# A change to a kernel

A Trainium2 kernel in Tile. Each change is traced through the code before it is run; then its result is given, and at the end why.

## The inputs

From the reference program:

~~~python
D_MODEL = 1024
BATCH = 1
SEQ = 128
DEPTH = 2
DEC_BATCH = 1
DEC_SEQ = 256
PAST_LEN = 128
GRID_W = 64
ROPE_BASE = 10000.0
CONV_W = 512
CONV_K = 31
DIFF_HEADS = 4
DIFF_HD = 64
DIFF_W = DIFF_HEADS * 2 * DIFF_HD
MLA_HEADS = 8
MLA_NOPE = 64
MLA_ROPE = 32
MLA_QK = MLA_NOPE + MLA_ROPE
MLA_V = 64
MLA_Q_RANK = 384
MLA_KV_RANK = 256
MLA_W = MLA_HEADS * MLA_V
N_BRANCH = 3
D_FF = 4 * D_MODEL
IN_COLS = 2 * CONV_W + 3 * DIFF_W + MLA_Q_RANK + MLA_KV_RANK + MLA_ROPE + N_BRANCH * D_MODEL
Q_BLOCK = 128
EPS = 1e-6
kernel_name = 'hybrid_diffusion_conformer_diffattn_mla_step'
_first_inputs = setup_inputs
_narrow_inputs = setup_inputs
~~~

The reference program's inputs, by name, type and shape:

~~~text
x_prompt: float32 [1, 128, 1024]
x_sample: float32 [1, 256, 1024]
cache_diff_k: float32 [1, 2, 128, 4, 128]
cache_diff_v: float32 [1, 2, 128, 4, 128]
cache_mla_ckv: float32 [1, 2, 128, 256]
cache_mla_kpe: float32 [1, 2, 128, 32]
c: float32 [1, 1024]
c_ctx: float32 [1024]
mod_w: float32 [2, 1024, 6144]
mod_b: float32 [2, 6144]
norm1_g: float32 [2, 1024]
w_in: float32 [2, 1024, 6304]
conv_dw: float32 [2, 31, 512]
conv_b: float32 [2, 512]
conv_norm_g: float32 [2, 512]
w_conv_out: float32 [2, 512, 1024]
diff_q_norm: float32 [2, 64]
diff_k_norm: float32 [2, 64]
diff_lambda: float32 [2, 4, 64]
diff_subln: float32 [2, 128]
w_diff_out: float32 [2, 512, 1024]
mla_q_a_norm: float32 [2, 384]
mla_kv_a_norm: float32 [2, 256]
w_uq: float32 [2, 384, 768]
w_ukv: float32 [2, 256, 1024]
mla_q_norm: float32 [2, 96]
mla_k_norm: float32 [2, 96]
w_mla_out: float32 [2, 512, 1024]
w_out: float32 [2, 1024, 1024]
norm2_g: float32 [2, 1024]
w_up: float32 [2, 1024, 4096]
w_down: float32 [2, 4096, 1024]
~~~

## The kernel

This version passes the check below. Parts that the changes do not touch are left out, as marked.

~~~python
import math
from contextlib import ExitStack
import numpy as np
import concourse.bacc as bacc
import concourse.bass as bass
import concourse.tile as tile
from concourse import mybir
from concourse.bass_utils import run_bass_kernel_spmd
from concourse.masks import make_identity
F32 = mybir.dt.float32
F32R = mybir.dt.float32r
I32 = mybir.dt.int32
BF16 = mybir.dt.bfloat16
AF = mybir.ActivationFunctionType
ALU = mybir.AluOpType
AX = mybir.AxisListType
PSUM = bass.MemoryType.PSUM
P = 128
D = 1024
KD = 8
L = 2
NP = 128
NS = 256
T = NP + NS
NT = 3
NK = 512
CB = 4
CK = 31
PAD = 15
UW = PAD + NP + PAD + NS + PAD
ZW = UW - 2 * PAD
ZSEG = ((0, 0, NP), (NP + PAD, NP, NS))
ZTOK = (0, NP + PAD, 2 * NP + PAD)
DH = 4
MH = 8
FB = 32
EPS = 1e-6
GRID_W = 64
SEGS = ((0, NP, 0), (NP, T, 1))
PV = {}
# ... lines 41 to 45 left out
PVW = _o
ROW = {}
# ... lines 48 to 51 left out
ROWW = _o
RT = {"dc": (0, 64), "dsn": (64, 128), "mc": (128, 160), "msn": (160, 192)}
RTW = 192
AB = 3
MODS = ((0, 1, 8, 8), (2, 2, 1, 4), (3, 1, 8, 8))
def weight_pieces():
    out = []
    def add(key, name, l, nkb, cols, per):
        for i, k0 in enumerate(range(0, nkb, per)):
            out.append(((l, *key, i), name, l, range(k0, min(k0 + per, nkb)), cols))
    def r(a, n):
        return list(range(a, a + n))
    def mod(l, s):
        for p in range(MODS[s][3]):
            a = MODS[s][0] * D + MODS[s][1] * p * P
            add(("mod", s, p), "mod_w", l, KD, r(a, P) + r(a + MODS[s][2] * P, P), 4)
    mod(0, 0)
    for l in range(L):
        for i in range(1 if l == 0 else AB):
# ... lines 71 to 88 left out
        if l == 0:
            mod(0, 2)
            mod(0, 1)
        for i in range(4):
            add(("g", 0, i), "w_in", l, KD, r(3232 + 256 * i, 256), 4)
# ... lines 94 to 96 left out
        for f in range(2):
            for i in range(8):
                add(("up", f, i), "w_up", l, KD, r(2048 * f + 256 * i, 256), 4)
            for i in range(4):
                for j, k0 in enumerate(range(16 * f, 16 * f + 16, 4)):
                    out.append(((l, "dn", f, i, j), "w_down", l, range(k0, k0 + 4), r(256 * i, 256)))
    return out
PIECES = weight_pieces()
WOFF = {}
_o = 0
for _k, _n, _l, _kb, _c in PIECES:
    WOFF[_k] = (_o, len(_kb), len(_c))
    _o += P * len(_kb) * len(_c)
WLEN = _o
PIECE = 1024
W = {"rm": 9, "rx": 8.5, "c0": 3.5, "c1": 2, "qh": 2, "mh": 5.5, "qT": 12.5, "kT": 20, "s0": 3.5, "s": 4.5, "t": 3, "od": 9, "mq": 7.5, "mk": 11.5, "ms": 7.5, "mt": 0.5, "ma": 2, "bc": 11}
ENGINES = {mybir.EngineType.PE, mybir.EngineType.Activation, mybir.EngineType.DVE}
SLOT = {"ot": 848, "z": 400, "tmp": 400, "tmpA": 400, "x": 512}
AHEAD = 400
SLOTS = {"h": 16, "z": 5, "ot": 1, "o": 12, "cq": 10, "G": 15, "tmp": 4, "tmpA": 3, "e": 3, "eT": 2, "x": 16}
PBANKS = {"mm": 3, "sc": 2, "tw": 1, "ta": 1, "av": 1}
TE = T + 2
class Body:
    def __init__(self, ctx, tc, t):
        self.tc, self.nc, self.t = tc, tc.nc, t
        self.V, self.A, self.E = self.nc.vector, self.nc.scalar, self.nc.tensor
        self.ctx = ctx
        self.n = 0
        self.todo, self.flags = [], set()
        self.cp = ctx.enter_context(tc.tile_pool(name="cp", bufs=1))
        self.wp = ctx.enter_context(tc.tile_pool(name="wp", bufs=1))
        self.hp = ctx.enter_context(tc.tile_pool(name="hp", bufs=1))
        self.dp = ctx.enter_context(tc.tile_pool(name="dp", bufs=1, space=bass.MemoryType.DRAM))
        self.ps = ctx.enter_context(tc.tile_pool(name="ps", bufs=1, space=PSUM))
    def nm(self, s):
        self.n += 1
        return f"{s}_{self.n}"
    def tl(self, pool, shape, tag, bufs=1, dt=F32):
        return pool.tile(shape, dt, tag=tag, name=self.nm(tag), bufs=bufs)
    def slot(self, tag, w=T, dt=F32):
        t = (self.xp if tag == "x" else self.hp).tile([P, SLOT.get(tag, T)], dt, tag=tag, name=self.nm(tag), bufs=SLOTS[tag])
        return t[:, :w]
    def psum(self, tag):
        return self.ps.tile([P, 512], F32, tag=tag, name=self.nm(tag),
                            bufs=PBANKS[tag])
    def raw(self, key, pool=None):
        off, nk, nc_ = WOFF[key]
        w = self.tl(pool or self.wp, [P, PIECE], "wr", 8 if pool else 4)
        with self.tc.high_priority(AHEAD):
            self.nc.sync.dma_start(
                out=w[:, : nk * nc_],
                in_=self.t["wts"][off : off + P * nk * nc_].rearrange("(p n) -> p n", p=P),
            )
        return w, nk, nc_
    def piece(self, key):
        return self.split(self.raw(key))
    def split(self, raw):
        w, nk, nc_ = raw
        n = nk * nc_
        hi = self.tl(self.wp, [P, PIECE], "wh", 4, F32R)
        lo = self.tl(self.wp, [P, PIECE], "wl", 3, F32R)
        with self.tc.high_priority(AHEAD):
            self.A.copy(hi[:, :n], w[:, :n])
            self.V.tensor_tensor(lo[:, :n], w[:, :n], hi[:, :n].bitcast(F32), ALU.subtract)
        return (hi[:, :n].rearrange("p (k c) -> p k c", k=nk),
                lo[:, :n].rearrange("p (k c) -> p k c", k=nk))
    def passes(self, ps, ah, al, bh, bl, start, stop):
        self.E.matmul(ps, ah, bh, start=start, stop=False)
        self.E.matmul(ps, ah, bl, start=False, stop=False)
        self.E.matmul(ps, al, bh, start=False, stop=stop)
    def fm(self, pss, keys, act, n=T, first=True, last=True):
        k0, nk = 0, len(act)
        for key in keys:
            hi, lo = self.piece(key)
            kn = hi.shape[1]
            for j, k in ((j, k) for j in range(len(pss)) for k in range(kn)):
                c = slice(j * P, j * P + P)
                ah, al = act[k0 + k]
                self.passes(pss[j][:, :n], hi[:, k, c], lo[:, k, c], ah, al, first and k0 + k == 0, last and k0 + k == nk - 1)
                yield 1
            k0 += kn
    def fm2(self, pss, keys, act, n=T):
        m = len(keys[0])
        per = len(act) // m
        for i in range(m):
            for ps, key in zip(pss, keys):
                yield from self.fm(ps, [key[i]], act[per * i : per * i + per], n, first=i == 0, last=i == m - 1)
    def tm(self, pss, n, keys, acts):
        k0, nk = 0, len(acts[0])
        for key in keys:
            hi, lo = self.piece(key)
            kn = hi.shape[1]
            for ps, act in zip(pss, acts):
                for k in range(kn):
                    ah, al = act[k0 + k]
                    self.passes(ps[:, :n], ah, al, hi[:, k, :], lo[:, k, :], k0 + k == 0, k0 + k == nk - 1)
                    yield n / T
            k0 += kn
    def after(self, n, f):
        self.todo.append([n, f])
    def tick(self, w):
        for e in self.todo:
            e[0] -= w
        while self.todo and self.todo[0][0] <= 0:
            self.todo.pop(0)[1]()
    def weave(self, main, *sides):
        st = [[g, 0, None] for g in sides]
        def step(e):
            if e[2] and e[2] not in self.flags:
                return False
            d = next(e[0], StopIteration)
            if d is StopIteration:
                st.remove(e)
            else:
                e[2] = d if isinstance(d, str) else None
                e[1] = 0 if e[2] else e[1] + d
            return True
        for w in main:
            if isinstance(w, str):
                while w not in self.flags:
                    assert any([step(e) for e in list(st)]), (w, [e[2] for e in st])
                continue
            self.tick(w)
            for e in list(st):
# ... lines 221 to 228 left out
    def finish(g):
        try:
            while True:
                next(g)
        except StopIteration as e:
            return e.value
    @staticmethod
    def tok(act, tt):
        s = slice(tt * P, tt * P + P)
        return [(h[:, s], l[:, s]) for h, l in act]
    def rsqrt(self, v, n):
        V = self.V
# ... lines 241 to 244 left out
        V.tensor_scalar(h, v.bitcast(I32), 1, None, op0=ALU.logical_shift_right)
# ... lines 246 to 255 left out
    def rstd_bc(self, acc, toks, ahead=0):
        V = self.V
        st = self.psum("tw")
        for i, o in enumerate(toks):
            self.E.matmul(st[:, i : i + 1], acc[:, o : o + P], self.ones[:, :1], start=True, stop=True)
        v = self.tl(self.hp, [P, 4], "nwv", 2)
        dg = self.slot("tmp")
        with self.tc.high_priority(ahead):
            V.tensor_scalar(v[:, :NT], st[:, :NT], EPS, None, op0=ALU.add)
            y = self.rsqrt(v[:, :NT], NT)
            for i in range(NT):
                self.link = V.tensor_scalar(dg[:, i * P : (i + 1) * P], self.ident, y[:, i : i + 1], None,
                                            op0=ALU.mult)
        yield W["bc"]
        bc = self.psum("tw")
        self.E.matmul(bc[:, :T], self.ones, dg, start=True, stop=True)
        yield 1
        return bc
    def square_acc(self, acc, src, scale, first, w=T, tag="tmp"):
        if first:
            self.A.activation(acc[:, :w], src, AF.Square, scale=scale)
        else:
            s = self.slot(tag, ZW)
            self.A.activation(s[:, :w], src, AF.Square, scale=scale)
            self.V.tensor_tensor(acc[:, :w], acc[:, :w], s[:, :w], ALU.add)
    def hl(self, tag="h", w=T):
        return self.slot(tag, w, F32R), self.slot(tag, w, F32R)
    @staticmethod
    def mod_cols(s, p):
        a, d = MODS[s][0] * KD + MODS[s][1] * p, MODS[s][2]
        return slice(a, a + d + 1, d)
    def mod_unit(self, l, s, p, pool=None):
        V, E = self.V, self.E
        ps = self.psum("mm" if pool is None or p % 2 else "av")
        for h in range(2):
            w, _, n = self.raw((l, "mod", s, p, h), pool)
            for j in range(4):
                E.matmul(ps[32 * j : 32 * j + 32, :256], self.cond[:, 4 * h + j, :], w[:, j * 256 : j * 256 + 256],
                         start=h == 0, stop=h == 1, tile_position=(0, 32 * j))
        m = self.tl(pool, [P, 256], "m", 5) if pool else self.slot("tmpA", 256)
        self.A.copy(m, ps[:, :256])
        def rest():
            pt = self.psum("tw")
            for i in range(2):
                E.transpose(pt[:, i * P : i * P + P], m[:, i * P : i * P + P], self.ident)
            t = self.tl(self.cp, [P, 2, 2], "modt", 2)
            V.tensor_reduce(t, pt[:, : 2 * P].rearrange("p (i j c) -> p i c j", i=2, j=4)[:, :, 0:2, :], AX.X, ALU.add)
            b = self.mod_cols(s, p)
            o = PV["modb"][0]
            V.tensor_tensor(self.modT[l][:, b, :], t, self.pv[l][:, o + b.start : o + b.stop : b.step]
                            .unsqueeze(2).to_broadcast([P, 2, 2]), ALU.add)
        if pool:
            return rest
        self.after(4, rest)
    def mod_block(self, l, b):
        V = self.V
        w = self.tl(self.xp, [P, D], "wm", 2)
        with self.tc.high_priority(AHEAD):
            self.nc.sync.dma_start(out=w, in_=self.t["modwT"][l, b * P : b * P + P, :])
        for c in range(2):
            j = self.slot("ot", 512).bitcast(BF16)
            V.scalar_tensor_tensor(j, w, 0.5, self.srow[:, c, :], ALU.mult, ALU.mult,
                                   accum_out=self.modT[l][:, b, c : c + 1])
        V.tensor_scalar(self.modT[l][:, b, :], self.modT[l][:, b, :],
                        self.pv[l][:, PV["modb"][0] + b : PV["modb"][0] + b + 1], None, op0=ALU.add)
    def scale_vec(self, l, blk, gname):
        a = self.tl(self.cp, [P, KD, 2], "scv", 2)
        g = self.pv[l][:, PV[gname][0] : PV[gname][1]]
        self.V.scalar_tensor_tensor(a, self.modT[l][:, blk : blk + KD, :], 1.0,
                                    g.unsqueeze(2).to_broadcast([P, KD, 2]), ALU.add, ALU.mult)
        return a
    def norm_consts(self, l, gname, sh, sc):
        self.na = self.scale_vec(l, sc, gname)
        self.nb = self.modT[l][:, sh : sh + KD, :]
    def ahead(self, b):
        V, A = self.V, self.A
        t = self.slot("tmp", TE)
        for s, e, c in SEGS:
            V.tensor_scalar(t[:, s:e], self.x[b][:, s:e], self.na[:, b, c : c + 1], None, op0=ALU.mult)
        V.tensor_copy(t[:, T:TE], self.nb[:, b, :])
        hi, lo = self.hl("x", TE)
        A.copy(hi, t)
        V.tensor_tensor(lo, t, hi.bitcast(F32), ALU.subtract)
        return hi, lo
    def norm_block(self, b, bc):
        g = self.norm_steps(b, bc)
        next(g)
        return next(g)
    def norm_steps(self, b, bc):
        hi, lo = self.hl()
        t = self.slot("tmpA")
        for s, e, c in SEGS:
            self.V.scalar_tensor_tensor(t[:, s:e], self.x[b][:, s:e], self.na[:, b, c : c + 1],
                                        bc[:, s:e], ALU.mult, ALU.mult)
            self.A.activation(hi[:, s:e], t[:, s:e], AF.Identity, bias=self.nb[:, b, c : c + 1], scale=1.0)
        yield
        for s, e, c in SEGS:
            self.V.scalar_tensor_tensor(lo[:, s:e], t[:, s:e], self.nb[:, b, c : c + 1], hi[:, s:e].bitcast(F32),
                                        ALU.add, ALU.subtract)
        yield hi, lo
    def rstd_sb(self, r, n):
        self.flags.discard("rstd")
        yield n
        bc = yield from self.rstd_bc(self.acc, (0, P, 2 * P), AHEAD)
        with self.tc.high_priority(AHEAD):
            self.A.copy(r, bc[:, :T])
        self.flags.add("rstd")
    def g_tile(self):
        return self.slot("G")
    def residual(self, l, ps, b, gate, ahead, sq):
        x = self.x[b]
        for s, e, c in SEGS:
            self.V.scalar_tensor_tensor(x[:, s:e], ps[:, s:e], self.modT[l][:, gate + b, c : c + 1],
                                        x[:, s:e], ALU.mult, ALU.add)
        if ahead:
            self.ah.append(self.ahead(b))
        if sq:
            if b == 0:
                self.acc = self.slot("z", ZW)
            self.square_acc(self.acc, x, 1.0 / 32.0, b == 0)
    def setup(self):
        nc, t, V = self.nc, self.t, self.V
        sp = ExitStack()
        self.sp = sp.enter_context(self.tc.tile_pool(name="sp", bufs=1))
        self.sp_close = sp.close
        craw = self.tl(self.cp, [P, KD, 2], "craw")
        self.cond = self.tl(self.cp, [P, KD, 32], "cond")
        th = self.tl(self.cp, [P, KD, 2], "cth")
        with self.tc.high_priority(1 << 16):
            nc.scalar.dma_start(out=craw, in_=t["cond"])
            V.memset(self.cond, 0.0)
            self.A.activation(th, craw, AF.Tanh, scale=0.5)
            V.tensor_scalar(th, th, 0.5, 0.5, op0=ALU.mult, op1=ALU.add)
            V.tensor_tensor(self.cond[:, :, 0:2], th, craw, ALU.mult)
        self.pv, self.modT = [], []
        for l in range(L):
            pv = self.tl(self.cp, [P, PVW], f"pv{l}")
            if l == 0:
                nc.gpsimd.dma_start(out=pv, in_=t["pv"][l])
            self.pv.append(pv)
            self.modT.append(self.tl(self.cp, [P, 48, 2], f"modT{l}"))
        self.x = [self.slot("G") for _ in range(KD)]
        self.xd = self.dp.tile([P, KD, T], F32, name="xd")
        self.ident = self.tl(self.cp, [P, P], "ident")
        make_identity(nc, self.ident)
# ... lines 401 to 405 left out
    def cond_rows(self):
        self.srow = self.tl(self.xp, [P, 2, D], "srow")
        self.nc.gpsimd.dma_start(out=self.srow, in_=self.t["condrow"].partition_broadcast(P))
        for c in range(2):
            for i in range(0, D, 256):
                th = self.slot("tmp", 256)
                v = self.srow[:, c, i : i + 256]
                self.A.activation(th, v, AF.Tanh, scale=0.5)
                self.V.scalar_tensor_tensor(v, th, 1.0, v, ALU.add, ALU.mult)
    def load_row(self, l, queue):
        self.rowt = self.tl(self.cp, [P, ROWW], "row")
        queue.dma_start(out=self.rowt, in_=self.t["row"][l].partition_broadcast(P))
    def consts(self):
        q = self.nc.sync
        q.dma_start(out=self.rt, in_=self.t["rope"])
        self.load_row(0, q)
        q.dma_start(out=self.pv[1], in_=self.t["pv"][1])
    def layer_consts(self, l):
        V, nc = self.V, self.nc
        row = self.rowt
        def r(n):
            return row[:, ROW[n][0] : ROW[n][1]]
# ... lines 428 to 452 left out
        self.neglam = self.tl(self.cp, [P, 1], "neglam")
        V.tensor_tensor(self.neglam, s[:, 1:2], s[:, 0:1], ALU.subtract)
        V.tensor_scalar(self.neglam, self.neglam, -li, None, op0=ALU.add)
        self.sub = self.tl(self.cp, [P, 1], "sub")
# ... lines 457 to 464 left out
    def rope(self, x, tab, n, w):
        V = self.V
        cg, sg = tab
        q = w // 4
        def half(a, k):
            return a.rearrange("p n (a h j) -> p n a h j", a=2, h=2)[:, :, :, k, :]
        for i in range(2):
            tm = self.slot("tmp", n * w).rearrange("p (n w) -> p n w", n=n)
            for h in range(2):
                V.tensor_tensor(half(tm, h), half(x[:, i], 1 - h),
# ... lines 475 to 477 left out
            V.tensor_tensor(x[:, i], x[:, i], tm, ALU.add)
    def sumsq(self, dst, src, scale, n, d, tag="tmp"):
        s = self.slot(tag, ZW)[:, : n * d].rearrange("p (n d) -> p n d", d=d)
        self.A.activation(s, src, AF.Square, scale=scale)
        self.V.tensor_reduce(dst, s, AX.X, ALU.add)
    def qkv(self, l, h, c):
        V, A, t = self.V, self.A, self.t
# ... lines 485 to 489 left out
        for i in range(3):
# ... lines 491 to 500 left out
            for tt, ps in enumerate(pss):
                if i == 2:
                    A.copy(v[:, tt, :], ps[:, :256])
                    if e:
                        V.tensor_copy(self.pe[:, tt, :], ps[:, 256:288])
                    continue
                A.copy(xs[:, tt, :], ps[:, :256])
                self.sumsq(ss[:, 4 * tt : 4 * tt + 4], xs[:, tt, :].rearrange("p (n d) -> p n d", d=64), 0.125, 4, 64)
            if i == 2:
                self.nc.scalar.dma_start(out=t["nv"][l][:, cs], in_=v[:, 0, :])
                self.flags.add(f"v{c}")
                continue
            V.tensor_scalar(ss, ss, EPS, None, op0=ALU.add)
            y = self.rsqrt(ss, NT * 4)
# ... lines 515 to 528 left out
    def qkv_T(self, l, c):
        A, E = self.A, self.E
        d = self.d[c]
        for i in range(2):
# ... lines 533 to 540 left out
            for hh in range(2):
# ... lines 542 to 544 left out
                if i == 0:
                    a, b = PV["dq"]
                    A.activation(dst[:, hh, 0:P], pt[:, 0:P], AF.Identity, scale=self.pv[l][:, a:b])
                    A.copy(dst[:, hh, P:T], pt[:, P:T])
                else:
                    A.copy(dst[:, hh, 0:T], pt[:, :T])
                yield W["qh"]
        self.flags.add(f"kT{c}")
    def cproj(self, l, h):
        V, A = self.V, self.A
        self.accq = self.slot("z", ZW)
        self.acck = self.slot("z", ZW)
        self.cq, self.hold = [], []
        for i in range(3):
            pss = [self.psum("mm") for _ in range(2 if i < 2 else 1)]
            yield from self.fm(pss, [(l, "c", i, k) for k in range(len(pss))], h)
            for j, ps in enumerate(pss):
                b = 2 * i + j
                if b < 3:
                    hi = self.slot("cq", T, F32R)
                    lo = self.slot("cq", T, F32R)
                    g = self.pv[l][:, PV["qa"][0] + b : PV["qa"][0] + b + 1]
                    A.activation(hi, ps[:, :T], AF.Identity, scale=g)
                    V.scalar_tensor_tensor(lo, ps[:, :T], g, hi.bitcast(F32), ALU.mult, ALU.subtract)
                    self.cq.append((hi, lo))
                    self.square_acc(self.accq, ps[:, :T], 384 ** -0.5, b == 0)
                else:
                    x = self.slot("z")
                    A.copy(x, ps[:, :T])
                    self.hold.append(x)
                    self.square_acc(self.acck, x, 1.0 / 16.0, b == 3)
        self.flags.add("c")
    def cproj_norms(self, l):
        V, A, E, t = self.V, self.A, self.E, self.t
# ... lines 579 to 581 left out
        for i in range(NT):
            E.matmul(st[:, i : i + 1], self.accq[:, i * P : i * P + P], self.ones[:, :1], start=True, stop=True)
        self.cqe = self.tl(self.ap, [P, NT], "cqe", 1)
        V.tensor_scalar(self.cqe, st[:, :NT], EPS, EPS, op0=ALU.add, op1=ALU.mult)
        self.flags.add("cqe")
        yield W["c1"]
        bc = yield from self.rstd_bc(self.acck, (0, P, 2 * P))
        cc = self.slot("tmp", 256).rearrange("p (b t) -> p b t", b=2)
        self.nc.sync.dma_start(out=cc, in_=t["cckvT"][l])
        ch = self.tl(self.ap, [P, 2, P], "cch", 1, F32R)
        cl = self.tl(self.ap, [P, 2, P], "ccl", 1, F32R)
        A.copy(ch, cc)
        V.tensor_tensor(cl, cc, ch.bitcast(F32), ALU.subtract)
        self.ckc = [(ch[:, b, :], cl[:, b, :]) for b in range(2)]
        self.ckv = []
        for b in range(2):
            x = self.hold[b]
            g = self.pv[l][:, PV["kva"][0] + b : PV["kva"][0] + b + 1]
            V.scalar_tensor_tensor(x, x, g, bc[:, :T], ALU.mult, ALU.mult)
            self.nc.scalar.dma_start(out=t["nckv"][l][:, b, :], in_=x[:, 0:P])
            hi = self.slot("cq", T, F32R)
            lo = self.slot("cq", T, F32R)
            A.copy(hi, x)
            V.tensor_tensor(lo, x, hi.bitcast(F32), ALU.subtract)
            self.ckv.append((hi, lo))
        yield 4
        kss = self.tl(self.ap, [P, 4], "kss", 1)
        pe = self.pe
        self.nc.scalar.dma_start(out=t["npe"][l], in_=pe[:, 0, :])
        sq = self.slot("tmp", P).rearrange("p (t d) -> p t d", t=4)
        V.tensor_tensor(sq, pe, pe, ALU.mult)
        V.tensor_reduce(kss, sq, AX.X, ALU.add)
# ... lines 614 to 622 left out
    def softmax2(self, q, k, tt, k0, n, scale, s1):
        V, A, E = self.V, self.A, self.E
# ... lines 625 to 627 left out
        if n <= 256 and q[0].shape[0] > 64:
            sc = self.psum("sc")
            parts = [sc[:, c * n : c * n + n] for c in range(2)]
            for c in range(2):
                E.matmul(parts[c], q[c][:, qs], k[c][:, ks], start=True, stop=True)
            V.tensor_reduce(nm, sc[:, : 2 * n].rearrange("p (c k) -> p c k", c=2), AX.X, ALU.max, negate=True)
        else:
            parts = []
            for c in range(2):
                sc = self.psum("sc")
                E.matmul(sc[:, :n], q[c][:, qs], k[c][:, ks], start=True, stop=True)
                V.tensor_reduce(nm[:, c : c + 1], sc[:, :n], AX.X, ALU.max, negate=True)
                parts.append(sc[:, :n])
        V.tensor_tensor(nm, nm, scale, ALU.mult)
        es = []
        for c in range(2):
            e = self.slot("e")
            A.activation(e[:, :n], parts[c], AF.Exp, bias=nm[:, c : c + 1], scale=scale[:, c : c + 1],
                         accum_out=s1[:, c : c + 1])
            es.append(e)
        return es
    def weightsT(self, e, n):
        pt = self.psum("ta")
        for j in range(0, n, P):
            self.E.transpose(pt[:, j : j + P], e[:, j : j + P], self.ident)
        eT = self.slot("eT")
        self.A.copy(eT[:, :n], pt[:, :n])
        return eT
    def to_fm(self, o, gain):
        V, A, E = self.V, self.A, self.E
        pt = self.psum("ta")
        for tt in range(NT):
            E.transpose(pt[:, tt * P : tt * P + P], o[:, tt, :], self.ident)
        hi = self.slot("o", T, F32R)
        lo = self.slot("o", T, F32R)
        A.activation(hi, pt[:, :T], AF.Identity, scale=gain)
        V.scalar_tensor_tensor(lo, pt[:, :T], gain, hi.bitcast(F32), ALU.mult, ALU.subtract)
        return hi, lo
    def diff_attention(self, c):
        V, A, E = self.V, self.A, self.E
# ... lines 668 to 689 left out
        for i, (tt, hd) in enumerate(units):
            nxt = scores(*units[i + 1]) if i + 1 < len(units) else None
            yield W["s"]
            k0, n = (0, P) if tt == 0 else (P, T)
# ... lines 694 to 701 left out
            if hd == 0:
                continue
            s1 = st[tt]
            a3 = av[:, :256].rearrange("p (h e) -> p h e", h=2)
            A.copy(o[:, :, tt, :], a3)
            m2 = ms[:, 2 * tt : 2 * tt + 2]
            self.sumsq(m2, o[:, :, tt, :], P ** -0.5, 2, P, "tmpA")
# ... lines 709 to 721 left out
        for k in range(2):
            self.od.append(self.to_fm(o[:, k], self.sub))
            yield 2
        self.flags.add(f"od{c}")
    def mla_q(self, l, g):
        V, A = self.V, self.A
# ... lines 728 to 731 left out
        pss = [self.psum("mm") for _ in range(NT)]
        yield from self.tm(pss, 384, [(l, "uq", g, 0), (l, "uq", g, 1)], [self.tok(self.cq, tt) for tt in range(NT)])
        yield "cqe"
        for tt, ps in enumerate(pss):
            A.copy(xs[:, tt, :], ps[:, :384])
            s4 = ss[:, 4 * tt : 4 * tt + 4]
            self.sumsq(s4, xs[:, tt, :].rearrange("p (n d) -> p n d", d=96), 96 ** -0.5, 4, 96)
# ... lines 739 to 748 left out
    def mla_kv(self, l, g):
        V, A = self.V, self.A
        yield "ckv"
        hi, lo = self.piece((l, "ukv", g, 0))
        vm = self.tl(self.ap, [P, 4, 256], "v", 3)
        ks = []
        for pr in range(2):
# ... lines 756 to 759 left out
            for i in range(2):
                tt = 2 * pr + i
                ps = self.psum("mm")
                act = self.tok(self.ckv, tt) if tt < NT else self.ckc
                for k in range(2):
                    self.passes(ps, *act[k], hi[:, k, :], lo[:, k, :], k == 0, k == 1)
                    yield 1.3
                p4 = ps.rearrange("p (n d) -> p n d", d=128)
                A.copy(kr[:, i, :, 0:64], p4[:, :, 0:64])
                A.copy(vm[:, tt, :].rearrange("p (n d) -> p n d", d=64), p4[:, :, 64:128])
                s4 = ss[:, 4 * i : 4 * i + 4]
                self.sumsq(s4, kr[:, i, :, 0:64], 96 ** -0.5, 4, 64)
# ... lines 772 to 775 left out
            V.tensor_tensor(kr[:, :, :, 64:96], self.kpe[:, 2 * pr : 2 * pr + 2, :].unsqueeze(2).to_broadcast([P, 2, 4, 32]),
                            y.rearrange("p (i n) -> p i n", i=2).unsqueeze(3).to_broadcast([P, 2, 4, 32]), ALU.mult)
            ks.append(kr)
        self.m[g].update(ks=ks, vm=vm)
        self.flags.add(f"mk{g}")
    def mla_T(self, l, g):
        A, E = self.A, self.E
# ... lines 783 to 800 left out
        for pr in range(2):
            kT = self.tl(self.ap, [P, 2, NK], "kT", 3)
            for i in range(2):
# ... lines 804 to 809 left out
                yield W["mh"]
            m["pairs"].append((qs[pr], kT))
        self.flags.add(f"mkT{g}")
    def mla_attention(self, g):
        V, A, E = self.V, self.A, self.E
        yield f"mkT{g}"
        pairs, vm, qsc = (self.m[g][n] for n in ("pairs", "vm", "qsc"))
        for pr, (qT, kT) in enumerate(pairs):
            for tt in range(NT):
# ... lines 819 to 828 left out
                for i in range(2):
                    eT.append(self.weightsT(es[i], n))
                    yield W["mt"] if i == 0 else W["ma"]
                if tt == 0:
# ... lines 833 to 842 left out
            hi, lo = self.slot("o", T, F32R), self.slot("o", T, F32R)
            A.copy(hi, av[:, :T])
            V.tensor_tensor(lo, av[:, :T], hi.bitcast(F32), ALU.subtract)
            self.om.append((hi, lo))
            self.flags.add(f"m{2 * g + pr}")
            yield 0.5
        self.flags.add(f"om{g}")
    def conv_in(self, l, b, act, rstd=None):
        V, A = self.V, self.A
        n = T if rstd is None else TE
        tag = "sc" if rstd is not None and b == 1 else "mm"
        pg, pa = self.psum(tag), self.psum(tag)
        yield from self.fm((pg, pa), [(l, "u", b, 0), (l, "u", b, 1)], act, n)
        if rstd is not None:
            yield "rstd"
        self.conv_gate(b, pg, pa, rstd)
    def conv_gate(self, b, pg, pa, rstd=None):
        V, A = self.V, self.A
        th = self.slot("tmp")
        if rstd is None:
            A.activation(th, pg[:, :T], AF.Tanh, scale=0.5)
        else:
            bias = self.tl(self.cp, [P, 4], "ubias")
            V.tensor_scalar(bias[:, 0:2], pg[:, T:TE], 0.5, None, op0=ALU.mult)
            V.tensor_tensor(th, pg[:, :T], rstd, ALU.mult)
            for s, e, c in SEGS:
                A.activation(th[:, s:e], th[:, s:e], AF.Tanh, scale=0.5, bias=bias[:, c : c + 1])
        if rstd is not None:
            V.tensor_copy(bias[:, 2:4], pa[:, T:TE])
            V.tensor_scalar(th, th, 1.0, None, op0=ALU.add)
            av = self.slot("tmp")
            V.tensor_tensor(av, pa[:, :T], rstd, ALU.mult)
        for (z0, s, n), (_, _, c) in zip(ZSEG, SEGS):
            u = self.u[:, b, PAD + z0 : PAD + z0 + n]
            if rstd is None:
                V.scalar_tensor_tensor(u, th[:, s : s + n], 1.0, pa[:, s : s + n], ALU.add, ALU.mult)
            else:
                V.scalar_tensor_tensor(u, av[:, s : s + n], bias[:, 2 + c : 3 + c], th[:, s : s + n], ALU.add, ALU.mult)
    def conv(self, l):
        z = [self.slot("z", ZW) for _ in range(CB)]
        cb = PV["cb"][0]
        acc = self.slot("z", ZW)
        for b in range(CB):
            self.V.tensor_scalar(z[b], self.u[:, b, 0:ZW], self.dw[:, b * CK : b * CK + 1],
                                 self.pv[l][:, cb + b : cb + b + 1], op0=ALU.mult, op1=ALU.add)
            for k in range(1, CK):
                self.V.scalar_tensor_tensor(z[b], self.u[:, b, k : k + ZW],
                                            self.dw[:, b * CK + k : b * CK + k + 1], z[b], ALU.mult, ALU.add)
            self.square_acc(acc, z[b], 512 ** -0.5, b == 0, ZW, "tmpA")
        self.z, self.zacc = z, acc
    def conv_norm(self):
        V, A = self.V, self.A
        yield "z"
        bc = yield from self.rstd_bc(self.zacc, ZTOK)
        for b in range(CB):
            ch = self.slot("cq", T, F32R)
            cl = self.slot("cq", T, F32R)
            g = self.cgh[:, b : b + 1]
            zr = self.slot("tmp", ZW)
            th = self.slot("tmp", ZW)
            for z0, s, n in ZSEG:
                V.tensor_tensor(zr[:, s : s + n], self.z[b][:, z0 : z0 + n], bc[:, s : s + n], ALU.mult)
            A.activation(th[:, :T], zr[:, :T], AF.Tanh, scale=g)
            V.scalar_tensor_tensor(zr[:, :T], th[:, :T], 1.0, zr[:, :T], ALU.add, ALU.mult)
            A.activation(ch, zr[:, :T], AF.Identity, scale=g)
            V.scalar_tensor_tensor(cl, zr[:, :T], g, ch.bitcast(F32), ALU.mult, ALU.subtract)
            self.oc.append((ch, cl))
            yield 0
        self.flags.add("oc")
    def gate(self, l, br, i, h):
        out = []
        pss = [self.psum("mm") for _ in range(2)]
        yield from self.fm(pss, [(l, "g", br, i, 0), (l, "g", br, i, 1)], h)
        for ps in pss:
            g = self.g_tile()
            self.A.activation(g, ps[:, :T], AF.Tanh, scale=0.5)
            out.append(g)
        return out
    def branch_out(self, l, key, i, o, gate, m):
        V = self.V
        tag = "sc" if key == "oc" else "mm"
        pss = [self.psum(tag) for _ in range(2)]
        yield from self.fm(pss, [(l, key, i, 0)], o)
        for j, ps in enumerate(pss):
            g = gate[j]
            V.scalar_tensor_tensor(g, g, 1.0, ps[:, :T], ALU.add, ALU.mult)
            if m is not None:
                V.tensor_tensor(m[2 * i + j], m[2 * i + j], g, ALU.add)
    def first_norm(self):
        V, m = self.V, self.modT[0]
# ... lines 933 to 935 left out
        def rest(b):
            rests[b]()
            g = PV["n1"][0] + b
            V.tensor_scalar(na[:, b, :], m[:, 8 + b, :], 1.0, self.pv[0][:, g : g + 1], op0=ALU.add, op1=ALU.mult)
        def norm(*bs):
            for b in bs:
                if b >= 0:
                    steps[b] = self.norm_steps(b, r)
                    next(steps[b])
                else:
                    h[~b] = next(steps[~b])
        def split(*ks):
            for k in ks:
                for c in range(2):
                    w[c, k] = self.split(raws[c, k])
        def conv(*ks):
            for k in ks:
                for c in range(2):
                    hi, lo = w[c, k // 4]
                    for j in range(2):
                        cs = slice(j * P, j * P + P)
                        self.passes(pss[c][j][:, :T], hi[:, k % 4, cs], lo[:, k % 4, cs], *h[k], k == 0, k == KD - 1)
        w, raws = {}, {}
        with self.tc.manual_schedule(engines=ENGINES):
# ... lines 960 to 965 left out
            for b in range(KD):
# ... lines 967 to 971 left out
                if b == 0:
                    next(rs)
                rests.append(self.mod_unit(0, 0, b, self.sp))
                if b == 1:
                    bc = self.finish(rs)
                    r = self.slot("G")
                    self.A.copy(r, bc[:, :T])
                if b == 2:
                    pss = [[self.psum(tag) for _ in range(2)] for tag in ("mm", "sc")]
# ... lines 981 to 997 left out
    def mixers(self, l):
# ... lines 999 to 1001 left out
        else:
            r = self.slot("G")
            def first():
                for b in range(AB):
                    yield from self.conv_in(l, b, self.ah, r)
            self.weave(first(), self.rstd_sb(r, W["rx"]))
            self.xs.close()
            h = [self.norm_block(b, r) for b in range(KD)]
        ap = ExitStack()
        self.ap = ap.enter_context(self.tc.tile_pool(name=f"ap{l}", bufs=1))
# ... lines 1012 to 1018 left out
        self.xp = self.xs.enter_context(self.tc.tile_pool(name=f"xp{l}", bufs=1))
# ... lines 1020 to 1022 left out
        for i in range(4):
            gc = yield from self.gate(l, 0, i, h)
            yield from self.branch_out(l, "oc", i, self.oc, gc, m)
            for b in (2 * i, 2 * i + 1):
                hi, lo = self.hl()
                self.A.activation(hi, m[b], AF.Copy, scale=0.5)
                self.V.scalar_tensor_tensor(lo, m[b], 0.5, hi.bitcast(F32), ALU.mult, ALU.subtract)
                out.append((hi, lo))
                x = self.slot("G")
                self.nc.gpsimd.dma_start(out=x, in_=self.t["xT"][:, b, :] if l == 0 else self.xd[:, b, :])
                self.x.append(x)
            if i == 0:
                self.cond_rows()
            for b in early[2 * i : 2 * i + 2]:
                self.mod_block(l, b)
        for i in range(0, 4, 2):
            pss = [[self.psum(tag) for _ in range(2)] for tag in ("mm", "sc")]
            keys = [[(l, "wo", c, k) for k in range(2)] for c in (i, i + 1)]
            if i == 0:
                yield from self.fm2(pss, keys, out)
            for c in range(2):
                if i > 0:
                    yield from self.fm(pss[c], keys[c], out)
                for j, ps in enumerate(pss[c]):
                    self.residual(l, ps, 2 * (i + c) + j, 16, True, True)
    def dense(self, l, h, m):
        units = [(s, p) for s in (2, 1) for p in range(MODS[s][3])] if l == 0 else []
        def unit(n):
            for _ in range(n):
                if units:
                    self.mod_unit(0, *units.pop(0))
                    yield 4
# ... lines 1055 to 1066 left out
        for i in range(4):
            m += yield from self.gate(l, 1, i, h)
            yield from unit(1)
            if l > 0 and i == 0:
                yield from self.mla_kv(l, 0)
            if i == (1 if l == 0 else 2):
                yield from self.mla_q(l, 1)
            if i == (2 if l == 0 else 3):
                yield from self.mla_kv(l, 1)
        yield "od1"
        for i in range(4):
            yield from self.branch_out(l, "od", i, self.od, m[2 * i : 2 * i + 2], None)
            yield from unit(1)
        self.flags.add("od")
        gm = []
        for i in range(4):
            gm += yield from self.gate(l, 2, i, h)
            yield from unit(1)
        yield "om1"
        self.conv(l)
        for i in range(4):
            yield from self.branch_out(l, "om", i, self.om, gm[2 * i : 2 * i + 2], m)
            if i == 0:
                self.flags.add("z")
            yield from unit(1)
        yield from unit(len(units))
        yield "oc"
    def chains(self, l):
        for c in range(2):
            yield from self.qkv_T(l, c)
        yield from self.cproj_norms(l)
        for g in range(2):
            yield from self.mla_T(l, g)
        yield from self.conv_norm()
    def attention(self):
        for c in range(2):
            yield from self.diff_attention(c)
        for g in range(2):
            yield from self.mla_attention(g)
    def mlp(self, l):
        V, A = self.V, self.A
        rstd = self.slot("G")
        side = self.rstd_sb(rstd, W["rm"])
        self.weave(self.mlp_dense(l, rstd), side)
    def mlp_dense(self, l, rstd):
        V, A = self.V, self.A
        act = self.ah
        last = l + 1 == L
        todo = [(l, b) for b in range(40, 48)] if l > 0 else []
        if not last:
            todo += [(l + 1, b) for b in (*range(16), *range(24, 40))]
        def mod():
            if todo:
                with self.tc.issue_after(self.link.ins):
                    self.mod_block(*todo.pop(0))
        for f in range(2):
            fs = []
            for i in range(0, 8, 2):
                pss = [[self.psum(tag) for _ in range(2)] for tag in ("mm", "sc")]
                keys = [[(l, "up", f, c, k) for k in range(2)] for c in (i, i + 1)]
                if f + i == 0:
                    yield from self.fm2(pss, keys, act, TE)
                    yield "rstd"
                for ps2, key in zip(pss, keys):
                    if f + i > 0:
                        yield from self.fm(ps2, key, act, TE)
                    for ps in ps2:
                        r = self.slot("tmp", TE)
                        V.tensor_copy(r[:, T:TE], ps[:, T:TE])
                        V.tensor_tensor(r[:, :T], ps[:, :T], rstd, ALU.mult)
                        for s, e, c in SEGS:
                            A.activation(r[:, s:e], r[:, s:e], AF.Relu, bias=r[:, T + c : T + c + 1])
                        A.activation(r[:, :T], r[:, :T], AF.Square)
                        hi, lo = self.slot("h", T, F32R), self.slot("o" if len(fs) < 12 else "cq", T, F32R)
                        A.copy(hi, r[:, :T])
                        V.tensor_tensor(lo, r[:, :T], hi.bitcast(F32), ALU.subtract)
                        fs.append((hi, lo))
                    mod()
            if f == 1 and not last:
                self.norm_consts(l + 1, "n1", 0, 8)
                self.ah = []
            for i in range(4):
                pp = [self.psum("mm" if i % 2 == 0 else "sc") for _ in range(2)]
                yield from self.fm(pp, [(l, "dn", f, i, j) for j in range(4)], fs)
                for j in range(2):
                    b = 2 * i + j
                    with self.tc.high_priority(2000):
                        self.residual(l, pp[j], b, 40, *[f == 1 and not last] * 2)
                    if f == 1:
                        dst = self.t["yT"] if last else self.xd
                        self.nc.scalar.dma_start(out=dst[:, b, :], in_=self.x[b])
                    mod()
    def run(self):
        self.setup()
        for l in range(L):
            if l > 0:
                self.load_row(l, self.nc.gpsimd)
                self.layer_consts(l)
            self.finish(self.mixers(l))
            self.mlp(l)
        self.xs.close()
def blocks(a, n):
    return np.ascontiguousarray(np.moveaxis(a.reshape(*a.shape[:-1], n, P), -1, 0))
def rope_tables():
    out = np.zeros((P, 2, RTW), np.float32)
    tok = np.arange(NS)
    pos = np.stack([tok // GRID_W, tok % GRID_W], 1).astype(np.float32)
    for w, cn, sn in ((64, "dc", "dsn"), (32, "mc", "msn")):
        half = w // 2
        inv = np.float32(10000.0) ** (-np.arange(0, half, 2, dtype=np.float32) / np.float32(half))
        ang = pos[:, :, None] * inv
        c, s = np.cos(ang), np.sin(ang)
        cc = np.stack([c, c], 2).reshape(NS, w)
        ss = np.stack([-s, s], 2).reshape(NS, w)
        for n, v in ((cn, cc), (sn, ss)):
            out[:, :, RT[n][0] : RT[n][1]] = v.reshape(2, P, w).transpose(1, 0, 2)
    return out
def arrays(i):
    f = {k: np.asarray(v) for k, v in i.items()}
    a = {}
    wts = np.empty(WLEN, np.float32)
    for key, name, l, kb, cols in PIECES:
        off, nk, nc_ = WOFF[key]
        w = f[name][l][kb[0] * P : (kb[-1] + 1) * P, :]
        c = np.asarray(cols)
        cuts = np.split(c, np.where(np.diff(c) != 1)[0] + 1)
        w = np.concatenate([w[:, q[0] : q[-1] + 1] for q in cuts], 1)
        wts[off : off + P * nk * nc_] = w.reshape(nk, P, nc_).transpose(1, 0, 2).reshape(-1)
    a["wts"] = wts
    x = np.concatenate([f["x_prompt"][0], f["x_sample"][0]], 0)
    a["xT"] = np.ascontiguousarray(x.reshape(T, KD, P).transpose(2, 1, 0))
    cond = np.stack([f["c_ctx"], f["c"][0]], 0)
# ... lines 1199 to 1204 left out
        def put(n, v):
            pv[l, : v.shape[0], PV[n][0] : PV[n][1]] = v
# ... lines 1207 to 1229 left out
OUTS = {"yT": (P, KD, T), "nk": (L, P, 512), "nv": (L, P, 512), "nckv": (L, P, 2, P), "npe": (L, P, 32)}
def kernel(**inputs):
    nc = bacc.Bacc("TRN2", target_bir_lowering=False, num_devices=1, dynamic_dma_scratch_size=2048)
    arr = arrays(inputs)
    t = {n: nc.dram_tensor(n, a.shape, mybir.dt.from_np(a.dtype), kind="ExternalInput").ap() for n, a in arr.items()}
    for n, s in OUTS.items():
        t[n] = nc.dram_tensor(n, s, F32, kind="ExternalOutput").ap()
# ... lines 1237 to 1244 left out
~~~

## The check

Each version is built for the chip and then run in the instruction-level simulator with its race detector on. The run must end, and the outputs must be finite and agree with the reference within bounds. A version can fail by a data race, a semaphore race, a deadlock, NaN or inf, wrong values, a read of memory that it has not written, or a refusal by the build. The simulator fills memory that was never written with NaN and refuses most reads of bytes that still belong to an earlier tile. Tile gives a tile its slot at its first write; tiles of one tag take their slots in the order in which the code first writes them, while other ready work may be reordered; a deadlock over slots is found when the kernel is built.

## Change 1, to the kernel above

~~~diff
--- before.py
+++ after.py
@@ -337,12 +337,12 @@
         A.copy(hi, t)
         V.tensor_tensor(lo, t, hi.bitcast(F32), ALU.subtract)
         return hi, lo
-    def norm_block(self, b, bc):
-        g = self.norm_steps(b, bc)
+    def norm_block(self, b, bc, tag="h"):
+        g = self.norm_steps(b, bc, tag)
         next(g)
         return next(g)
-    def norm_steps(self, b, bc):
-        hi, lo = self.hl()
+    def norm_steps(self, b, bc, tag="h"):
+        hi, lo = self.hl(tag)
         t = self.slot("tmpA")
         for s, e, c in SEGS:
             self.V.scalar_tensor_tensor(t[:, s:e], self.x[b][:, s:e], self.na[:, b, c : c + 1],
@@ -1119,28 +1119,44 @@
             if todo:
                 with self.tc.issue_after(self.link.ins):
                     self.mod_block(*todo.pop(0))
+        def square(ps, fs, ahead):
+            if ahead:
+                r = self.slot("tmp", TE)
+                V.tensor_copy(r[:, T:TE], ps[:, T:TE])
+                V.tensor_tensor(r[:, :T], ps[:, :T], rstd, ALU.mult)
+                for s, e, c in SEGS:
+                    A.activation(r[:, s:e], r[:, s:e], AF.Relu, bias=r[:, T + c : T + c + 1])
+            else:
+                r = self.slot("tmp", T)
+                A.activation(r, ps[:, :T], AF.Relu)
+            A.activation(r[:, :T], r[:, :T], AF.Square)
+            hi, lo = self.slot("h", T, F32R), self.slot("o" if len(fs) < 12 else "cq", T, F32R)
+            A.copy(hi, r[:, :T])
+            V.tensor_tensor(lo, r[:, :T], hi.bitcast(F32), ALU.subtract)
+            fs.append((hi, lo))
         for f in range(2):
             fs = []
             for i in range(0, 8, 2):
                 pss = [[self.psum(tag) for _ in range(2)] for tag in ("mm", "sc")]
                 keys = [[(l, "up", f, c, k) for k in range(2)] for c in (i, i + 1)]
                 if f + i == 0:
-                    yield from self.fm2(pss, keys, act, TE)
-                    yield "rstd"
+                    for k in range(2):
+                        for c in range(2):
+                            if (k, c) == (1, 1):
+                                yield "rstd"
+                                h = [self.norm_block(b, rstd, "x") for b in range(4)]
+                            yield from self.fm(pss[c], [keys[c][k]], act[4 * k : 4 * k + 4], TE, first=k == 0, last=k == 1)
+                    for b in range(4):
+                        h.append(self.norm_block(4 + b, rstd, "x"))
+                        square(pss[b // 2][b % 2], fs, True)
+                    act = h
+                    for _ in range(2):
+                        mod()
+                    continue
                 for ps2, key in zip(pss, keys):
-                    if f + i > 0:
-                        yield from self.fm(ps2, key, act, TE)
+                    yield from self.fm(ps2, key, act)
                     for ps in ps2:
-                        r = self.slot("tmp", TE)
-                        V.tensor_copy(r[:, T:TE], ps[:, T:TE])
-                        V.tensor_tensor(r[:, :T], ps[:, :T], rstd, ALU.mult)
-                        for s, e, c in SEGS:
-                            A.activation(r[:, s:e], r[:, s:e], AF.Relu, bias=r[:, T + c : T + c + 1])
-                        A.activation(r[:, :T], r[:, :T], AF.Square)
-                        hi, lo = self.slot("h", T, F32R), self.slot("o" if len(fs) < 12 else "cq", T, F32R)
-                        A.copy(hi, r[:, :T])
-                        V.tensor_tensor(lo, r[:, :T], hi.bitcast(F32), ALU.subtract)
-                        fs.append((hi, lo))
+                        square(ps, fs, False)
                     mod()
             if f == 1 and not last:
                 self.norm_consts(l + 1, "n1", 0, 8)
~~~

### Trace

1. Hunks in order.
 - Hunk 1: `norm_block` and `norm_steps` gain `tag="h"`, passed to `self.hl(tag)`. This touches tags "h", "x" and "tmpA".
 - Hunk 2a: a local `square(ps, fs, ahead)` is added. It touches tags "tmp", "h", "o", "cq" and the PSUM tags "mm" and "sc".
 - Hunk 2b: `fm2` for the first four up-projection columns is written out as a k/c loop. `yield "rstd"` and four `norm_block(b, rstd, "x")` calls come before the last quarter.
 - Hunk 2c: four more norm blocks alternate with `square(..., True)`, then `act = h`, two `mod()` calls and `continue`.
 - Hunk 2d: all other up groups run `self.fm(ps2, key, act)` at width T and `square(ps, fs, False)`.

2. Other callers of hunk 1: `steps[b] = self.norm_steps(b, r)` in `first_norm` and `self.norm_block(b, r)` in `mixers` still get "h". For "x", `hl("x")` uses w=T=384 and dtype F32R, so `slot` gives a view of a [P, 512] tile in `self.xp`. The pool is open during the MLP: `mixers` enters `xp{l}` into `self.xs`, and the printed closes are in the next layer's `mixers` and at the end of `run`. `mod_block` also takes "wm" from that pool inside the MLP.

3. Does the written-out loop keep the accumulation groups? (k,c) runs (0,0), (0,1), (1,0), (1,1), which is `fm2`'s order.
 - In `fm`, `len(act[4*k:4*k+4])` is 4, so nk=4. `start` is set at k=0, j-th bank, first block, pass one. `stop` is set at k=1, block 3, pass three.
 - Each of the four outputs owns one bank: two of the three "mm", two of the two "sc". No second group opens in any of them before `square` reads. The rule that one group's `first_mm` clears a whole bank × quadrant (the Trainium skill, PSUM page) therefore has nothing else to destroy.
 - Width TE=386 fits 512 columns.

4. Can "rstd" be passed on a stale flag? `rstd_sb` discards the flag on its first step.
 - The main generator yields 8 per `fm` call, so 24 units precede the wait, against 32 before.
 - The side needs W["rm"]=9, then 11, then 1, so 21 in all. Part of `weave` is left out, so exact stepping is not visible.
 - If the side is merely late, the printed loop `while w not in self.flags: assert any([step(e) ...])` forces it.
 - Premature passage would need the side never to be stepped during 24 units. The passing version with "rm"=9 has the same first-step behaviour. Even then `rstd` would have no writer when read, which the visible 21 < 24 budget argues against.
 - `self.link`, used by `mod`, is set inside `rstd_bc`. Both `mod()` calls still come after the wait.

5. Slots of tag "x", 16 of them. `self.ah` holds 8 blocks × (hi, lo) = 16, all occupied at entry.
 - The first four norm blocks want 8 slots. Are 8 free?
 - `act[0:4]` is read only in (0,0) and (0,1), both traced before the norm blocks. Its 8 tiles are thus released by matmuls that need none of the new tiles.
 - The last four norm blocks want 8 more. `act[4:8]` is last read in (1,1), traced just before them.
 - Block 0 takes what ah[0] leaves, block 3 what ah[3] leaves, block 4 what ah[4] leaves, block 7 what ah[7] leaves. No old tile is read after its replacement is first written, since `act = h` follows.
 - That closes the slot-deadlock suspicion for the entry.

6. Does anything queued on Activation or Vector close a cycle? Matmuls (1,1) need their split piece: `A.copy` into "wh" and a Vector subtract into "wl", with `high_priority(AHEAD)`.
 - Norm blocks 0 to 3 are traced earlier and wait only for (0,1) matmuls and `rstd`.
 - The (0,1) matmuls need still earlier splits. `rstd` needs `acc`, two "tw" tiles and one "tmp".
 - Every edge points backward in trace order, so even strict in-order queues finish.

7. Later "x" use. `h` lives through f=0 and the f=1 up groups, ending at i=6. With `not last`, `self.ahead(b)` then writes 16 new "x" tiles in the f=1 down residuals. `high_priority(2000)` may advance them, but their slots wait for those up matmuls, which wait for nothing in `ahead`. The old `act` had the same lifetime and tile count.

8. What do the norm blocks read?
 - `self.x[b]` is the residual after the mixers. Its next writer is `residual` in the f=0 down pass, traced after all eight norm blocks, so the write-after-read is tracked on the tile even at priority 2000.
 - `self.na` and `self.nb` are the ones `ahead` used to build `ah`. The only printed replacement is `norm_consts(l + 1, ...)` at f=1, after all norm blocks. The norm blocks are the last readers of the old "scv" tile, and it keeps its slot until they have finished.
 - `mod_block` in layer 1 writes columns 40 to 47 of `modT[1]`, disjoint from the n2 shift; in layer 0 it writes `modT[1]`.
 - `rstd` is a [P, 384] SBUF "G" tile written by `A.copy(r, bc[:, :T])`. Its last reader now comes earlier than before.

9. Values. `ah` is x·na plus two columns nb. The old group computes relu(rstd·(W·x·na) + W·nb), and `square(True)` repeats that line for line.
 - A norm block gives hi+lo = x·na·rstd + nb, so W·h is already the biased value and `Relu` straight from PSUM is the same function.
 - The columns T and T+1 are not needed. `fm` defaults n=T, the rhs views are 384 wide, and `square(False)` reads only `ps[:, :T]`. No unwritten column 384 or 385 is read.
 - f=1 also uses `h`, made from the x before f=0's residual, as `ah` was.

10. Order of `fs`. The first group appends pss[0][0], pss[0][1], pss[1][0], pss[1][1], which `pss[b // 2][b % 2]` gives for b=0..3.
 - Groups i=2,4,6 add four each, total 16. "h" holds 16 hi tiles, "o" 12 lo tiles, "cq" 4 of 10.
 - `norm_block(..., "x")` takes no "h" slot; with the default tag it would have needed 16 more.
 - "tmpA" has 3 slots and each norm's t dies at its lo write. "tmp" is one tile per `square`, 4 slots.

11. Operand legality. `A.activation(r, ps[:, :T], AF.Relu)` reads PSUM fp32 into SBUF, which is allowed. The norm's `scalar_tensor_tensor` takes two full-partition SBUF tensors and a [P,1] scalar, all starting in quadrant 0, so the VectorE hang condition on differing quadrants (the Trainium skill, VectorE page) is not met. F32R outputs match those of `ahead`. No pool grows.

12. Count of `mod()`: two for the first group, two for each later group, eight for down, 16 per f. Layer 1's blocks 40 to 47 are finished by 8 calls before its first down residual reads them, as before.

13. Weighing. The riskiest new access is the reuse of "x" slots while `act[4:8]` is still being read. It closes on the slice `act[4 * k : 4 * k + 4]` together with norm blocks 4 to 7 standing after the (1,1) `fm`. The unseen part of `weave` leaves a small doubt about the earlier "rstd" wait. The forecast is that the version builds, ends and agrees with the reference.

Verdict before the run: it passes the check (chance of passing: 88 in 100).

### Result

The version passed the check. It also gave the right result on a Trainium2 chip.

## Why change 1 passed

A near version read memory that it had not written, or went out of bounds:

~~~text
RuntimeError: Attempt to read data for sbuf tensor modT1_7_84 (id: 12) accessed memory that's partially uninitialized
~~~

From that version to this one:

~~~diff
--- before.py
+++ after.py
@@ -1151,5 +1151,6 @@
                         square(pss[b // 2][b % 2], fs, True)
                     act = h
-                    mod()
+                    for _ in range(2):
+                        mod()
                     continue
                 for ps2, key in zip(pss, keys):
~~~

The fragile place is the count of `mod()` calls, because each call pops only one entry with `self.mod_block(*todo.pop(0))` and nothing drains `todo` afterwards. In layer 0, `todo` holds blocks 0 to 15 and 24 to 39 of layer 1, which is 32 entries.

The change takes the first group out of the `for ps2, key` loop, whose two trips each called `mod()`. `for _ in range(2): mod()` restores both. Each `f` then makes 2 + 3·2 + 8 = 16 calls, 32 over both, which is exactly the list.

The near version had a single `mod()` there, so it made 31 calls. The entry left over is block 39, whose columns of `modT[1]` then have no writer. The message names `modT1` as "partially uninitialized", which fits. The reader is likely layer 1's scale vector over blocks 32 to 39, since `scale_vec` reads `KD` blocks at once. The message names no instruction, and the n2 call is in left-out lines.

The deciding rule comes from the code (there must be at least as many calls as entries) and from the checker, which refuses unwritten bytes. The matmul, slot and value changes hold as well: `act = h` follows the last use of `act[4:8]`, and the later groups run at width T.

The trace in hindsight. The forecast was right. Step 12 came closest: it counted "16 per f", which is correct, but compared it only with layer 1's eight blocks. It never set 2·16 = 32 against layer 0's 32 entries, where there is no slack, and step 13 named the "x" slots as the riskiest access instead. Recounted: 24 yields before the wait against 32, 9 + 11 + 1 = 21 for the side, 16 "x" tiles, 16 `fs` pairs. Step 4 rested partly on left-out lines of `weave`; the pass settles that doubt for the simulator, and the chip run gave the right result.

To carry over. When one trip of a loop is peeled off and that loop also drains a work list through a side call, count the calls over the whole run against the list's length for every layer, and do not stop at the layer with slack.
